# A change to a kernel

A Trainium2 kernel in Tile. Each change is traced through the code before it is run; then its result is given, and at the end why.

## The inputs

From the reference program:

~~~python
D_MODEL = 1024
BATCH = 1
SEQ = 512
DEPTH = 1
DEC_BATCH = 1
DEC_SEQ = 64
PAST_LEN = 512
CHUNK = 64
D_A = D_MODEL
D_B = D_MODEL
CONV_A_WIDTH = 3
CONV_B_WIDTH = 31
D_FF = 2816
D_IN = 3 * D_A + 2 * D_B + 2 * D_MODEL
EPS = 1e-6
kernel_name = "hybrid_streaming_conv_encoder_step"
_drawn_inputs = setup_inputs
def setup_inputs(seed: int = 0) -> dict:
    key = jax.random.key(seed)
    k = jax.random.split(key, 24)
    f32 = jnp.float32
    def nrm(kk, shape, scale):
        return jax.random.normal(kk, shape, f32) * scale
    def gain(kk, shape):
        return 1.0 + 0.02 * jax.random.normal(kk, shape, f32)
    L = DEPTH
    return {
        "x_prompt": nrm(k[0], (BATCH, SEQ, D_MODEL), 1.0),
        "x_sample": nrm(k[1], (DEC_BATCH, DEC_SEQ, D_MODEL), 1.0),
        "cache_conv_a": nrm(k[2], (L, DEC_BATCH, CONV_A_WIDTH - 1, D_A), 1.0),
        "cache_conv_b": nrm(k[3], (L, DEC_BATCH, CONV_B_WIDTH - 1, D_B), 1.0),
        "ffn1_norm": gain(k[4], (L, D_MODEL)),
        "ffn1_w_gate_up": nrm(k[5], (L, D_MODEL, 2 * D_FF), D_MODEL ** -0.5),
        "ffn1_w_down": nrm(k[6], (L, D_FF, D_MODEL), D_FF ** -0.5),
        "mix_norm": gain(k[7], (L, D_MODEL)),
        "w_in": nrm(k[8], (L, D_MODEL, D_IN), D_MODEL ** -0.5),
        "conv_a_w": nrm(k[9], (L, CONV_A_WIDTH, D_A), CONV_A_WIDTH ** -0.5),
        "conv_b_w": nrm(k[10], (L, CONV_B_WIDTH, D_B), CONV_B_WIDTH ** -0.5),
        "conv_b_bias": nrm(k[11], (L, D_B), 0.02),
        "conv_b_ln_g": gain(k[12], (L, D_B)),
        "conv_b_ln_b": nrm(k[13], (L, D_B), 0.02),
        "w_a_out": nrm(k[14], (L, D_A, D_MODEL), D_A ** -0.5),
        "w_b_out": nrm(k[15], (L, D_B, D_MODEL), D_B ** -0.5),
        "w_out": nrm(k[16], (L, D_MODEL, D_MODEL), D_MODEL ** -0.5),
        "ffn2_norm": gain(k[17], (L, D_MODEL)),
        "ffn2_w_gate_up": nrm(k[18], (L, D_MODEL, 2 * D_FF), D_MODEL ** -0.5),
        "ffn2_w_down": nrm(k[19], (L, D_FF, D_MODEL), D_FF ** -0.5),
        "final_norm": gain(k[20], (D_MODEL,)),
    }
def setup_inputs(seed=0):
    import zlib
    import numpy as np
    out = dict(_drawn_inputs(seed))
    spreads = {}
    factors = {'ffn1_norm': 4.79,
     'conv_b_bias': 5.01,
     'conv_b_ln_g': 46.387,
     'conv_b_ln_b': 45.075,
     'ffn2_norm': 8.0,
     'final_norm': 8.704,
     'cache_conv_a': 5.662}
    for name, (base, spread) in spreads.items():
        noise = np.random.default_rng([zlib.crc32(name.encode()), seed]).standard_normal(out[name].shape)
        drawn = base * np.exp(spread * noise) if base else spread * noise
        out[name] = __import__('jax').numpy.asarray(drawn.astype(out[name].dtype))
    for name, factor in factors.items():
        out[name] = (out[name] * factor).astype(out[name].dtype)
    return out
~~~

## The kernel

This version passes the check below.

~~~python
from contextlib import ExitStack, contextmanager
import concourse.bass as bass
import concourse.tile as tile
from concourse import mybir
from concourse._compat import with_exitstack
F32 = mybir.dt.float32
F32R = mybir.dt.float32r
I32 = mybir.dt.int32
AF = mybir.ActivationFunctionType
ALU = mybir.AluOpType
P = 128
D = 1024
KT = D // P
DFF = 2816
FT = DFF // P
SEQ = 512
DSEQ = 64
T = SEQ + DSEQ
H = T // 2
EPS = 1e-6
WA, WB = 3, 31
HA, HB = WA - 1, WB - 1
LA = HA + SEQ + HA + DSEQ
LB = HB + SEQ + HB + DSEQ
R_N1, R_NM, R_N2, R_NF = 0, 1, 2, 3
R_CA = 4
R_CB = R_CA + WA
R_BIAS = R_CB + WB
R_LG, R_LB = R_BIAS + 1, R_BIAS + 2
R_HA = R_LB + 1
R_HB = R_HA + HA
NPAR = R_HB + HB
NHIST = 2 * HB + 2 * HA
GROUPS = (range(0, FT // 2), range(FT // 2, FT))
LATE = range(5, KT)
FIRST_KS = (1, 3, 4)
FIRST_AT = (1, 3)
WARM = 10
POOL_TAPS = 11
@with_exitstack
def tile_encoder_step(
    ctx: ExitStack,
    tc: tile.TileContext,
    x, params, ffn1_gu, ffn1_dn, w_in, w_a_out, w_b_out, w_out, ffn2_gu, ffn2_dn,
    y, hist,
):
    nc = tc.nc
    cpool = ctx.enter_context(tc.tile_pool(name="cpool", bufs=1))
    wraw = ctx.enter_context(tc.tile_pool(name="wraw", bufs=3))
    wsp = ctx.enter_context(tc.tile_pool(name="wsp", bufs=3))
    act = ctx.enter_context(tc.tile_pool(name="act", bufs=38))
    conv = ctx.enter_context(tc.tile_pool(name="conv", bufs=KT))
    tmp = ctx.enter_context(tc.tile_pool(name="tmp", bufs=4))
    rpool = ctx.enter_context(tc.tile_pool(name="rpool", bufs=1))
    mmps = ctx.enter_context(tc.tile_pool(name="mmps", bufs=3, space=bass.MemoryType.PSUM))
    auxps = ctx.enter_context(tc.tile_pool(name="auxps", bufs=2, space=bass.MemoryType.PSUM))
    uid = [0]
    def nm(s):
        uid[0] += 1
        return f"{s}_{uid[0]}"
    def atile(dt=F32, n=T):
        return act.tile([P, LB], dt, tag="act", name=nm("act"))[:, :n]
    def ctile():
        return conv.tile([P, T], F32, tag="c", name=nm("c"))
    def ttile():
        return tmp.tile([P, T], F32, tag="tmp", name=nm("tmp"))
    def psum2():
        return mmps.tile([P, 2, 512], F32, tag="mm", name=nm("mm"))
    def halves(ap):
        return ap.rearrange("p (s n) -> p s n", s=2)
    def half(ap, s):
        return ap[:, s * H : (s + 1) * H]
    @contextmanager
    def background():
        at = tc.cur_priority
        tc.cur_priority = at + 1_000_000
        yield
        tc.cur_priority = at
    ones = cpool.tile([P, P], F32, tag="ones", name="ones")
    nc.gpsimd.memset(ones, 1.0)
    ones_r = cpool.tile([P, P], F32R, tag="ones_r", name="ones_r")
    eps = cpool.tile([P, 1], F32, tag="eps", name="eps")
    nc.gpsimd.memset(eps, EPS)
    prm_src = params.rearrange("p (r j) -> p r j", j=KT)
    gains = cpool.tile([P, R_CA, KT], F32, tag="gains", name="gains")
    nc.scalar.dma_start(gains, prm_src[:, :R_CA, :])
    prm = cpool.tile([P, NPAR - R_CA, KT], F32, tag="prm", name="prm")
    hst = cpool.tile([P, KT, NHIST], F32, tag="hst", name="hst")
    X = [cpool.tile([P, T], F32, tag=f"x{j}", name=f"x{j}") for j in range(KT)]
    def table(func):
        t = cpool.tile([P, 1], F32, tag="table", name=nm("table"))
        nc.scalar.activation(t, eps, func)
    table(AF.Silu)
    nc.scalar.copy(ones_r, ones)
    warm = auxps.tile([P, 512], F32, tag="aux", name="warm")
    for _ in range(WARM):
        nc.tensor.matmul(warm[:, :P], ones, ones, start=True, stop=True)
    def par(j, r, n=1):
        return gains[:, r : r + n, j] if r < R_CA else prm[:, r - R_CA : r - R_CA + n, j]
    class Stream:
        def __init__(self, ahead):
            self.src, self.ready, self.ahead, self.done = [], {}, ahead, 0
        def add(self, w, row0, k, col0, eng="dve", kept=False):
            ap = w[0, row0 : row0 + k * P, col0 : col0 + P].rearrange("(k p) n -> p k n", p=P)
            self.src.append((ap, k, eng, kept))
            return len(self.src) - 1
        def prep(self):
            n = self.done
            self.done += 1
            ap, k, eng, kept = self.src[n]
            raw = wraw.tile([P, KT, P], F32, tag="raw", name=nm("raw"))[:, :k, :]
            nc.sync.dma_start(raw, ap)
            if kept:
                hi, lo = (atile(F32R, k * P).rearrange("p (k n) -> p k n", n=P) for _ in range(2))
            else:
                hi, lo = (
                    wsp.tile([P, KT, P], F32R, tag=t, name=nm(t))[:, :k, :] for t in ("whi", "wlo")
                )
            nc.scalar.copy(hi, raw)
            e = nc.gpsimd if eng == "pool" else nc.vector
            e.tensor_tensor(lo, raw, hi.bitcast(F32), op=ALU.subtract)
            self.ready[n] = (hi, lo)
        def get(self, n):
            while self.done < min(len(self.src), n + 1 + self.ahead):
                self.prep()
            return self.ready.pop(n)
    ws = Stream(2)
    plan = {}
    def plan_tile(name, w, row0, ks, col0, **how):
        plan[name] = []
        for k in ks:
            plan[name].append(ws.add(w, row0, k, col0, **how))
            row0 += k * P
    FIRST = [("f1", "g", 0), ("f1", "u", 0), ("f1", "g", 1)]
    def gu_col(part, i):
        return i * P + (DFF if part == "u" else 0)
    def plan_ffn(f, gu, dn):
        for g, grp in enumerate(GROUPS):
            for i in grp:
                for part in "gu":
                    if (f, part, i) not in plan:
                        plan_tile((f, part, i), gu, 0, (KT,), gu_col(part, i))
            for j in range(KT):
                kept = f == "f2" and g == 1 and j in LATE
                plan_tile(
                    (f, "d", g, j), dn, grp[0] * P, (4, 4, 3) if kept else (6, 5), j * P, kept=kept
                )
    for name in FIRST:
        plan[name] = []
    row = 0
    for k in FIRST_KS:
        for name in FIRST:
            plan[name].append(ws.add(ffn1_gu, row, k, gu_col(*name[1:]), kept=True))
        row += k * P
    plan_ffn("f1", ffn1_gu, ffn1_dn)
    for j in range(KT):
        for b in (4, 3):
            plan_tile(("p", b, j), w_in, 0, (KT,), b * D + j * P)
    for j in range(KT):
        for b in (1, 2, 0):
            plan_tile(("p", b, j), w_in, 0, (KT,), b * D + j * P)
    for j in range(KT):
        plan_tile(("p", 5, j), w_in, 0, (KT,), 5 * D + j * P)
        plan_tile(("ya", j), w_a_out, 0, (KT,), j * P)
    for j in range(KT):
        plan_tile(("p", 6, j), w_in, 0, (KT,), 6 * D + j * P)
    for j in range(KT):
        plan_tile(("yb", j), w_b_out, 0, (KT,), j * P)
    for j in range(KT):
        plan_tile(("o", j), w_out, 0, (KT,), j * P)
    plan_ffn("f2", ffn2_gu, ffn2_dn)
    def mm(ps, w, kk, xs, first, last, parts=(0, 1)):
        (whi, wlo), (xh, xl) = w, xs
        for n, (a, b) in enumerate(((whi, xh), (whi, xl), (wlo, xh))):
            for s in parts:
                nc.tensor.matmul(
                    ps[:, s, :H], a[:, kk, :], half(b, s),
                    start=first and n == 0, stop=last and n == 2,
                )
    def chunks(name):
        got = []
        for n in plan[name]:
            w = ws.get(n)
            got += [(w, kk) for kk in range(ws.src[n][1])]
        return got
    early = {}
    def product(name, xs):
        if name in early:
            return early.pop(name)[:, :, :H]
        ps = psum2()
        k = 0
        for n in plan[name]:
            w = ws.get(n)
            for kk in range(ws.src[n][1]):
                mm(ps, w, kk, xs[k], k == 0, k == len(xs) - 1)
                k += 1
        return ps[:, :, :H]
    def split(v):
        hi, lo = atile(F32R), atile(F32R)
        nc.scalar.copy(hi, v)
        nc.vector.tensor_tensor(lo, v, hi.bitcast(F32), op=ALU.subtract)
        return hi, lo
    def split_scaled(v, g):
        hi, lo = atile(F32R), atile(F32R)
        nc.scalar.activation(hi, v, AF.Copy, scale=g)
        nc.vector.scalar_tensor_tensor(lo, v, g, hi.bitcast(F32), op0=ALU.mult, op1=ALU.subtract)
        return hi, lo
    class Sum:
        def __init__(self):
            self.acc = rpool.tile([P, T], F32, tag="acc", name=nm("acc"), bufs=2)
            self.n, self.last = 0, None
        def out(self):
            self.n += 1
            if self.n == 1:
                return self.acc
            self.last = ttile()
            return self.last
        def add(self, e):
            if 1 < self.n < KT:
                e.tensor_tensor(self.acc, self.acc, self.last, op=ALU.add)
        def square(self, v, adds, by=None):
            if by is nc.gpsimd:
                by.tensor_tensor(self.out(), v, v, op=ALU.mult)
            else:
                nc.scalar.activation(self.out(), v, AF.Square)
            self.add(adds)
        def plain(self, v):
            self.n += 1
            if self.n == 1:
                nc.gpsimd.tensor_copy(self.acc, v)
            elif self.n < KT:
                nc.gpsimd.tensor_tensor(self.acc, self.acc, v, op=ALU.add)
            else:
                self.last = v
        def total(self, s):
            p = auxps.tile([P, 512], F32, tag="aux", name=nm("aux"))[:, :H]
            nc.tensor.matmul(p, ones, half(self.acc, s), start=True, stop=False)
            nc.tensor.matmul(p, ones, half(self.last, s), start=False, stop=True)
            return p
    def rsqrt(out, a, scr):
        nc.vector.tensor_scalar(
            out.bitcast(I32), a.bitcast(I32), -0.5, 1597463007.0, op0=ALU.mult, op1=ALU.add
        )
        for _ in range(3):
            nc.vector.scalar_tensor_tensor(scr, out, -0.5, out, op0=ALU.mult, op1=ALU.mult)
            nc.vector.tensor_tensor(scr, scr, a, op=ALU.mult)
            nc.vector.scalar_tensor_tensor(out, scr, 1.5, out, op0=ALU.add, op1=ALU.mult)
    def rstd(total, parts=(0, 1)):
        a = ttile()
        r = rpool.tile([P, T], F32, tag="r", name=nm("r"), bufs=2)
        for s in parts:
            nc.vector.tensor_scalar(
                half(a, s), total.total(s), 1.0 / D, EPS, op0=ALU.mult, op1=ALU.add
            )
        span = slice(parts[0] * H, (parts[-1] + 1) * H)
        rsqrt(r[:, span], a[:, span], ttile()[:, span])
        return r
    ss = Sum()
    xg = []
    for j in range(KT):
        nc.sync.dma_start(X[j], x[j * P : (j + 1) * P, :])
        if j == 0:
            for _ in FIRST:
                ws.prep()
        xg.append(split_scaled(X[j], par(j, R_N1)))
        if j in FIRST_AT:
            for _ in FIRST:
                ws.prep()
    nc.sync.dma_start(prm, prm_src[:, R_CA:, :])
    for j in range(KT):
        ss.square(X[j], nc.vector, nc.scalar if j % 2 else nc.gpsimd)
    first = {name: psum2() for name in FIRST}
    firstw = {}
    for name in FIRST:
        firstw[name] = []
        for n in plan[name]:
            w = ws.ready.pop(n)
            firstw[name] += [(w, kk) for kk in range(ws.src[n][1])]
    for k in range(KT):
        if k == 5:
            R1 = rstd(ss)
        for name in FIRST:
            w, kk = firstw[name][k]
            mm(first[name], w, kk, xg[k], k == 0, k == KT - 1)
    early.update(first)
    def update(j, ps):
        nc.vector.scalar_tensor_tensor(halves(X[j]), ps, 0.5, halves(X[j]), op0=ALU.mult, op1=ALU.add)
    def ffn(f, xg, sums, finish, R=None):
        for g, grp in enumerate(GROUPS):
            hs = []
            for i in grp:
                t = ttile()
                ps = product((f, "g", i), xg)
                if R is None:
                    R = rstd(sums)
                nc.vector.tensor_tensor(halves(t), ps, halves(R), op=ALU.mult)
                nc.scalar.activation(t, t, AF.Silu)
                nc.gpsimd.tensor_tensor(t, t, R, op=ALU.mult)
                ps = product((f, "u", i), xg)
                nc.vector.tensor_tensor(halves(t), ps, halves(t), op=ALU.mult)
                hs.append(split(t))
            if g == 0:
                for j in range(KT):
                    update(j, product((f, "d", g, j), hs))
            else:
                finish(hs)
    def finish1(hs):
        for j in range(KT):
            update(j, product(("f1", "d", 1, j), hs))
            nxg.append(split_scaled(X[j], par(j, R_NM)))
            nss.square(X[j], nc.gpsimd)
    nss, nxg = Sum(), []
    ffn("f1", xg, ss, finish1, R1)
    ss, xg = nss, nxg
    def gated(name, xs, t, dst, h):
        ps = product(name, xs)
        for d0, s, n0, n in ((h, 0, 0, H), (h + H, 1, 0, SEQ - H), (2 * h + SEQ, 1, SEQ - H, DSEQ)):
            nc.vector.tensor_tensor(
                dst[:, d0 : d0 + n], ps[:, s, n0 : n0 + n], t[:, s * H + n0 : s * H + n0 + n],
                op=ALU.mult,
            )
    def history(dst, h, j, r_h, col):
        nc.gpsimd.memset(dst[:, :h], 0.0)
        nc.gpsimd.tensor_copy(dst[:, h + SEQ : 2 * h + SEQ], par(j, r_h, h))
    def keep_history(src, h, length, j, col):
        nc.gpsimd.tensor_copy(hst[:, j, col : col + h], src[:, SEQ : SEQ + h])
        nc.gpsimd.tensor_copy(hst[:, j, col + h : col + 2 * h], src[:, length - h : length])
    lnsum = Sum()
    R = None
    C = []
    pool_taps, dve_taps = [], []
    def taps_of(j, G):
        N = LB - HB
        w = []
        def tap(k):
            gk, t = G[:, k : k + N], par(j, R_CB + k)
            n = k - POOL_TAPS
            if k == 0:
                w.append(conv.tile([P, LB], F32, tag="wp", name=nm("wp"), bufs=2)[:, :N])
                nc.scalar.activation(w[0], gk, AF.Identity, scale=t, bias=par(j, R_BIAS))
            elif n < 0:
                v = conv.tile([P, LB], F32, tag="pt", name=nm("pt"), bufs=2)[:, :N]
                nc.scalar.activation(v, gk, AF.Copy, scale=t)
                nc.gpsimd.tensor_tensor(w[0], w[0], v, op=ALU.add)
            elif n < 2:
                w.append(conv.tile([P, LB], F32, tag="w", name=nm("w"), bufs=2)[:, :N])
                if n == 0:
                    nc.vector.scalar_tensor_tensor(w[1], gk, t, w[0], op0=ALU.mult, op1=ALU.add)
                else:
                    nc.vector.tensor_scalar(w[2], gk, t, None, op0=ALU.mult)
            else:
                v = w[1 + n % 2]
                nc.vector.scalar_tensor_tensor(v, gk, t, v, op0=ALU.mult, op1=ALU.add)
        def total():
            c = ctile()
            for o, i, n in ((0, 0, SEQ), (SEQ, HB + SEQ, DSEQ)):
                nc.vector.tensor_tensor(
                    c[:, o : o + n], w[1][:, i : i + n], w[2][:, i : i + n], op=ALU.add
                )
            lnsum.plain(c)
            C.append(c)
        for k in range(WB):
            (pool_taps if k < POOL_TAPS else dve_taps).append((j, lambda k=k: tap(k)))
        dve_taps.append((j, total))
    def fill(dve=4, pool=3):
        for _ in range(min(pool, len(pool_taps))):
            pool_taps.pop(0)[1]()
        for _ in range(min(dve, len(dve_taps))):
            if pool_taps and pool_taps[0][0] <= dve_taps[0][0]:
                break
            dve_taps.pop(0)[1]()
    for j in range(KT):
        t = ttile()
        ps = product(("p", 4, j), xg)
        if R is None:
            R = rstd(ss)
        nc.vector.tensor_tensor(halves(t), ps, halves(R), op=ALU.mult)
        nc.scalar.activation(t, t, AF.Sigmoid)
        nc.gpsimd.tensor_tensor(t, t, R, op=ALU.mult)
        fill()
        G = atile(F32, LB)
        history(G, HB, j, R_HB, 0)
        gated(("p", 3, j), xg, t, G, HB)
        keep_history(G, HB, LB, j, 0)
        taps_of(j, G)
        fill()
    R2 = rpool.tile([P, T], F32, tag="r2", name="r2")
    nc.gpsimd.tensor_tensor(R2, R, R, op=ALU.mult)
    AB = []
    for j in range(KT):
        t = ttile()
        ps = product(("p", 1, j), xg)
        nc.vector.tensor_tensor(halves(t), ps, halves(R2), op=ALU.mult)
        fill()
        G = atile(F32, LA)
        history(G, HA, j, R_HA, 2 * HB)
        gated(("p", 2, j), xg, t, G, HA)
        keep_history(G, HA, LA, j, 2 * HB)
        N = LA - HA
        w = atile(F32, N)
        nc.scalar.activation(w, G[:, 0:N], AF.Copy, scale=par(j, R_CA))
        for k in range(1, WA):
            nc.vector.scalar_tensor_tensor(
                w, G[:, k : k + N], par(j, R_CA + k), w, op0=ALU.mult, op1=ALU.add
            )
        fill()
        ps = product(("p", 0, j), xg)
        a = ttile()
        nc.vector.tensor_tensor(halves(a), ps, halves(R), op=ALU.mult)
        for o, i, n in ((0, 0, SEQ), (SEQ, HA + SEQ, DSEQ)):
            nc.vector.tensor_tensor(a[:, o : o + n], a[:, o : o + n], w[:, i : i + n], op=ALU.mult)
        AB.append(split(a))
        fill()
    nc.scalar.dma_start(hist.rearrange("(j p) n -> p j n", p=P), hst)
    M, SGB, BA = [], [], []
    def center():
        mu = ttile()
        for s in range(2):
            nc.scalar.mul(half(mu, s), lnsum.total(s), 1.0 / D)
        var = Sum()
        for j in range(KT):
            nc.vector.tensor_tensor(C[j], C[j], mu, op=ALU.subtract)
            var.square(C[j], nc.vector if j % 2 else nc.gpsimd)
        return var
    def swish(j, RL):
        nc.vector.tensor_tensor(C[j], C[j], RL, op=ALU.mult)
        t = ttile()
        nc.scalar.activation(t, C[j], AF.Sigmoid, scale=par(j, R_LG), bias=par(j, R_LB))
        nc.vector.tensor_scalar(C[j], C[j], par(j, R_LG), par(j, R_LB), op0=ALU.mult, op1=ALU.add)
        nc.vector.tensor_tensor(t, t, C[j], op=ALU.mult)
        BA.append(split(t))
    for j in range(KT):
        fill(6)
        if j == KT - 1:
            fill(len(dve_taps), len(pool_taps))
            var = center()
        t = ttile()
        ps = product(("p", 5, j), xg)
        nc.vector.tensor_tensor(halves(t), ps, halves(R), op=ALU.mult)
        nc.scalar.activation(t, t, AF.Sigmoid)
        ps = product(("ya", j), AB)
        if j < KT - 2:
            m = atile()
        else:
            m = conv.tile([P, LB], F32, tag="w", name=nm("w"), bufs=2)[:, :T]
        nc.vector.tensor_tensor(halves(m), ps, halves(t), op=ALU.mult)
        M.append(m)
        fill(6)
    for j in range(KT):
        if j == 2:
            RL = rstd(var)
        sg = atile()
        ps = product(("p", 6, j), xg)
        nc.vector.tensor_tensor(halves(sg), ps, halves(R), op=ALU.mult)
        nc.scalar.activation(sg, sg, AF.Sigmoid)
        SGB.append(sg)
        if j >= 3:
            swish(j - 3, RL)
    for j in range(KT - 3, KT):
        swish(j, RL)
    MS = []
    for j in range(KT):
        ps = product(("yb", j), BA)
        nc.vector.tensor_tensor(halves(SGB[j]), ps, halves(SGB[j]), op=ALU.mult)
        nc.vector.tensor_tensor(M[j], M[j], SGB[j], op=ALU.add)
        MS.append(split(M[j]))
    ss = Sum()
    xg = []
    for j in range(KT):
        ps = product(("o", j), MS)
        nc.vector.tensor_tensor(halves(X[j]), ps, halves(X[j]), op=ALU.add)
        xg.append(split_scaled(X[j], par(j, R_N2)))
        ss.square(X[j], nc.gpsimd)
    def finish2(hs):
        fsum = Sum()
        for j in range(LATE[0]):
            update(j, product(("f2", "d", 1, j), hs))
            fsum.square(X[j], nc.gpsimd)
        late = {}
        ydst = y.rearrange("(q a p) t -> q p a t", a=2, p=P)
        for s in range(2):
            fsum.n = LATE[0]
            for j in LATE:
                if s == 0:
                    late[j] = chunks(("f2", "d", 1, j))
                ps = psum2()
                for k, (w, kk) in enumerate(late[j]):
                    mm(ps, w, kk, hs[k], k == 0, k == len(hs) - 1, parts=(s,))
                xj = half(X[j], s)
                nc.vector.scalar_tensor_tensor(xj, ps[:, s, :H], 0.5, xj, op0=ALU.mult, op1=ALU.add)
                sq = half(fsum.out(), s)
                nc.scalar.activation(sq, xj, AF.Square)
                if j < KT - 1:
                    nc.gpsimd.tensor_tensor(half(fsum.acc, s), half(fsum.acc, s), sq, op=ALU.add)
            ys = []
            for q in range(KT // 2):
                yt = atile()
                for a in range(2):
                    nc.scalar.activation(
                        half(yt, a), half(X[2 * q + a], s), AF.Copy, scale=par(2 * q + a, R_NF)
                    )
                ys.append(yt)
            RF = half(rstd(fsum, (s,)), s)
            for q, yt in enumerate(ys):
                e = nc.gpsimd if q == 1 else nc.vector
                for a in range(2):
                    e.tensor_tensor(half(yt, a), half(yt, a), RF, op=ALU.mult)
                d = nc.scalar if q % 2 else nc.sync
                d.dma_start(ydst[q, :, :, s * H : (s + 1) * H], halves(yt))
    ffn("f2", xg, ss, finish2)
_WEIGHTS = [
    'ffn1_w_gate_up', 'ffn1_w_down', 'w_in', 'w_a_out', 'w_b_out', 'w_out', 'ffn2_w_gate_up',
    'ffn2_w_down',
]
def kernel(**inputs):
    import numpy as _np
    import concourse.bacc as _bacc
    import concourse.tile as _tile
    from concourse import mybir as _mybir
    from concourse.bass_utils import run_bass_kernel_spmd as _run
    def rows(name):
        return _np.asarray(inputs[name]).reshape(-1, D)
    x = _np.ascontiguousarray(_np.concatenate([rows('x_prompt'), rows('x_sample')]).T)
    params = _np.concatenate([rows(n) for n in (
        'ffn1_norm', 'mix_norm', 'ffn2_norm', 'final_norm', 'conv_a_w', 'conv_b_w', 'conv_b_bias',
        'conv_b_ln_g', 'conv_b_ln_b', 'cache_conv_a', 'cache_conv_b')])
    params = _np.ascontiguousarray(
        params.reshape(NPAR, KT, P).transpose(2, 0, 1)).reshape(P, NPAR * KT)
    nc = _bacc.Bacc("TRN2", target_bir_lowering=False, num_devices=1)
    arrays, args = {}, []
    given = {'x': x, 'params': params}
    given.update((n, _np.ascontiguousarray(inputs[n])) for n in _WEIGHTS)
    for name, a in given.items():
        arrays[f"in_{name}_dram"] = a
        args.append(nc.dram_tensor(f"in_{name}_dram", a.shape, _mybir.dt.from_np(a.dtype), kind="ExternalInput").ap())
    for name, shape in (("y", (D, T)), ("hist", (D, NHIST))):
        args.append(nc.dram_tensor(f"out_{name}_dram", shape, F32, kind="ExternalOutput").ap())
    with _tile.TileContext(nc) as tc:
        tile_encoder_step(tc, *args)
    r = _run(nc, [arrays], core_ids=[0]).results[0]
    y = _np.ascontiguousarray(r["out_y_dram"].T)
    hist = _np.ascontiguousarray(r["out_hist_dram"].T)[None, None]
    b, a = 2 * HB, 2 * HB + HA
    return (
        y[None, :SEQ], y[None, SEQ:],
        hist[:, :, b:a], hist[:, :, :HB], hist[:, :, a:], hist[:, :, HB:b],
    )
~~~

## The check

Each version is built for the chip and then run in the instruction-level simulator with its race detector on. The run must end, and the outputs must be finite and agree with the reference within bounds. A version can fail by a data race, a semaphore race, a deadlock, NaN or inf, wrong values, a read of memory that it has not written, or a refusal by the build. The simulator fills memory that was never written with NaN and refuses most reads of bytes that still belong to an earlier tile. Tile gives a tile its slot at its first write; tiles of one tag take their slots in the order in which the code first writes them, while other ready work may be reordered; a deadlock over slots is found when the kernel is built. The race detector takes semaphore waits and drains, with what follows from them, as order. Queue order serves between TensorE's matmuls and transposes, except in the row-tile case below; on another engine it does not order a compute instruction's write after an earlier compute instruction's read, whatever the distance. It also counts as data races, when nothing orders them, two engines on one PSUM bank and 32-partition quadrant, reads included; two matmuls from different row tiles of one tiling mode into one bank and quadrant; and two Pool instructions in which different Q7 cores both read or both write the same 16 partitions, the cores being counted from each operand's start partition. A wait on an engine's compute instruction covers its earlier compute instructions. Most reads of SBUF or PSUM bytes last written under another tensor's name are refused, padding included.

## Change 1, to the kernel above

~~~diff
--- before.py
+++ after.py
@@ -1,4 +1,4 @@
-from contextlib import ExitStack, contextmanager
+from contextlib import ExitStack
 import concourse.bass as bass
 import concourse.tile as tile
 from concourse import mybir
@@ -37,6 +37,14 @@
 FIRST_AT = (1, 3)
 WARM = 10
 POOL_TAPS = 11
+class Ordered:
+    def __init__(self, tc, engine):
+        self.tc, self.engine = tc, engine
+    def __getattr__(self, op):
+        fn = getattr(self.engine, op)
+        def call(*args, **kwargs):
+            return self.tc.keep_in_program_order(fn(*args, **kwargs))
+        return call
 @with_exitstack
 def tile_encoder_step(
     ctx: ExitStack,
@@ -45,6 +53,9 @@
     y, hist,
 ):
     nc = tc.nc
+    pe, dve, sca, pool = (
+        Ordered(tc, e) for e in (nc.tensor, nc.vector, nc.scalar, nc.gpsimd)
+    )
     cpool = ctx.enter_context(tc.tile_pool(name="cpool", bufs=1))
     wraw = ctx.enter_context(tc.tile_pool(name="wraw", bufs=3))
     wsp = ctx.enter_context(tc.tile_pool(name="wsp", bufs=3))
@@ -70,31 +81,25 @@
         return ap.rearrange("p (s n) -> p s n", s=2)
     def half(ap, s):
         return ap[:, s * H : (s + 1) * H]
-    @contextmanager
-    def background():
-        at = tc.cur_priority
-        tc.cur_priority = at + 1_000_000
-        yield
-        tc.cur_priority = at
     ones = cpool.tile([P, P], F32, tag="ones", name="ones")
-    nc.gpsimd.memset(ones, 1.0)
+    pool.memset(ones, 1.0)
     ones_r = cpool.tile([P, P], F32R, tag="ones_r", name="ones_r")
     eps = cpool.tile([P, 1], F32, tag="eps", name="eps")
-    nc.gpsimd.memset(eps, EPS)
+    pool.memset(eps, EPS)
     prm_src = params.rearrange("p (r j) -> p r j", j=KT)
     gains = cpool.tile([P, R_CA, KT], F32, tag="gains", name="gains")
-    nc.scalar.dma_start(gains, prm_src[:, :R_CA, :])
+    sca.dma_start(gains, prm_src[:, :R_CA, :])
     prm = cpool.tile([P, NPAR - R_CA, KT], F32, tag="prm", name="prm")
     hst = cpool.tile([P, KT, NHIST], F32, tag="hst", name="hst")
     X = [cpool.tile([P, T], F32, tag=f"x{j}", name=f"x{j}") for j in range(KT)]
     def table(func):
         t = cpool.tile([P, 1], F32, tag="table", name=nm("table"))
-        nc.scalar.activation(t, eps, func)
+        sca.activation(t, eps, func)
     table(AF.Silu)
-    nc.scalar.copy(ones_r, ones)
+    sca.copy(ones_r, ones)
     warm = auxps.tile([P, 512], F32, tag="aux", name="warm")
     for _ in range(WARM):
-        nc.tensor.matmul(warm[:, :P], ones, ones, start=True, stop=True)
+        pe.matmul(warm[:, :P], ones, ones, start=True, stop=True)
     def par(j, r, n=1):
         return gains[:, r : r + n, j] if r < R_CA else prm[:, r - R_CA : r - R_CA + n, j]
     class Stream:
@@ -116,8 +121,8 @@
                 hi, lo = (
                     wsp.tile([P, KT, P], F32R, tag=t, name=nm(t))[:, :k, :] for t in ("whi", "wlo")
                 )
-            nc.scalar.copy(hi, raw)
-            e = nc.gpsimd if eng == "pool" else nc.vector
+            sca.copy(hi, raw)
+            e = pool if eng == "pool" else dve
             e.tensor_tensor(lo, raw, hi.bitcast(F32), op=ALU.subtract)
             self.ready[n] = (hi, lo)
         def get(self, n):
@@ -173,7 +178,7 @@
         (whi, wlo), (xh, xl) = w, xs
         for n, (a, b) in enumerate(((whi, xh), (whi, xl), (wlo, xh))):
             for s in parts:
-                nc.tensor.matmul(
+                pe.matmul(
                     ps[:, s, :H], a[:, kk, :], half(b, s),
                     start=first and n == 0, stop=last and n == 2,
                 )
@@ -197,13 +202,13 @@
         return ps[:, :, :H]
     def split(v):
         hi, lo = atile(F32R), atile(F32R)
-        nc.scalar.copy(hi, v)
-        nc.vector.tensor_tensor(lo, v, hi.bitcast(F32), op=ALU.subtract)
+        sca.copy(hi, v)
+        dve.tensor_tensor(lo, v, hi.bitcast(F32), op=ALU.subtract)
         return hi, lo
     def split_scaled(v, g):
         hi, lo = atile(F32R), atile(F32R)
-        nc.scalar.activation(hi, v, AF.Copy, scale=g)
-        nc.vector.scalar_tensor_tensor(lo, v, g, hi.bitcast(F32), op0=ALU.mult, op1=ALU.subtract)
+        sca.activation(hi, v, AF.Copy, scale=g)
+        dve.scalar_tensor_tensor(lo, v, g, hi.bitcast(F32), op0=ALU.mult, op1=ALU.subtract)
         return hi, lo
     class Sum:
         def __init__(self):
@@ -219,37 +224,37 @@
             if 1 < self.n < KT:
                 e.tensor_tensor(self.acc, self.acc, self.last, op=ALU.add)
         def square(self, v, adds, by=None):
-            if by is nc.gpsimd:
+            if by is pool:
                 by.tensor_tensor(self.out(), v, v, op=ALU.mult)
             else:
-                nc.scalar.activation(self.out(), v, AF.Square)
+                sca.activation(self.out(), v, AF.Square)
             self.add(adds)
         def plain(self, v):
             self.n += 1
             if self.n == 1:
-                nc.gpsimd.tensor_copy(self.acc, v)
+                pool.tensor_copy(self.acc, v)
             elif self.n < KT:
-                nc.gpsimd.tensor_tensor(self.acc, self.acc, v, op=ALU.add)
+                pool.tensor_tensor(self.acc, self.acc, v, op=ALU.add)
             else:
                 self.last = v
         def total(self, s):
             p = auxps.tile([P, 512], F32, tag="aux", name=nm("aux"))[:, :H]
-            nc.tensor.matmul(p, ones, half(self.acc, s), start=True, stop=False)
-            nc.tensor.matmul(p, ones, half(self.last, s), start=False, stop=True)
+            pe.matmul(p, ones, half(self.acc, s), start=True, stop=False)
+            pe.matmul(p, ones, half(self.last, s), start=False, stop=True)
             return p
     def rsqrt(out, a, scr):
-        nc.vector.tensor_scalar(
+        dve.tensor_scalar(
             out.bitcast(I32), a.bitcast(I32), -0.5, 1597463007.0, op0=ALU.mult, op1=ALU.add
         )
         for _ in range(3):
-            nc.vector.scalar_tensor_tensor(scr, out, -0.5, out, op0=ALU.mult, op1=ALU.mult)
-            nc.vector.tensor_tensor(scr, scr, a, op=ALU.mult)
-            nc.vector.scalar_tensor_tensor(out, scr, 1.5, out, op0=ALU.add, op1=ALU.mult)
+            dve.scalar_tensor_tensor(scr, out, -0.5, out, op0=ALU.mult, op1=ALU.mult)
+            dve.tensor_tensor(scr, scr, a, op=ALU.mult)
+            dve.scalar_tensor_tensor(out, scr, 1.5, out, op0=ALU.add, op1=ALU.mult)
     def rstd(total, parts=(0, 1)):
         a = ttile()
         r = rpool.tile([P, T], F32, tag="r", name=nm("r"), bufs=2)
         for s in parts:
-            nc.vector.tensor_scalar(
+            dve.tensor_scalar(
                 half(a, s), total.total(s), 1.0 / D, EPS, op0=ALU.mult, op1=ALU.add
             )
         span = slice(parts[0] * H, (parts[-1] + 1) * H)
@@ -266,9 +271,10 @@
         if j in FIRST_AT:
             for _ in FIRST:
                 ws.prep()
+        if j % 2:
+            for i in (j - 1, j):
+                ss.square(X[i], dve, sca if i % 2 else pool)
     nc.sync.dma_start(prm, prm_src[:, R_CA:, :])
-    for j in range(KT):
-        ss.square(X[j], nc.vector, nc.scalar if j % 2 else nc.gpsimd)
     first = {name: psum2() for name in FIRST}
     firstw = {}
     for name in FIRST:
@@ -284,7 +290,7 @@
             mm(first[name], w, kk, xg[k], k == 0, k == KT - 1)
     early.update(first)
     def update(j, ps):
-        nc.vector.scalar_tensor_tensor(halves(X[j]), ps, 0.5, halves(X[j]), op0=ALU.mult, op1=ALU.add)
+        dve.scalar_tensor_tensor(halves(X[j]), ps, 0.5, halves(X[j]), op0=ALU.mult, op1=ALU.add)
     def ffn(f, xg, sums, finish, R=None):
         for g, grp in enumerate(GROUPS):
             hs = []
@@ -293,11 +299,11 @@
                 ps = product((f, "g", i), xg)
                 if R is None:
                     R = rstd(sums)
-                nc.vector.tensor_tensor(halves(t), ps, halves(R), op=ALU.mult)
-                nc.scalar.activation(t, t, AF.Silu)
-                nc.gpsimd.tensor_tensor(t, t, R, op=ALU.mult)
+                dve.tensor_tensor(halves(t), ps, halves(R), op=ALU.mult)
+                sca.activation(t, t, AF.Silu)
+                pool.tensor_tensor(t, t, R, op=ALU.mult)
                 ps = product((f, "u", i), xg)
-                nc.vector.tensor_tensor(halves(t), ps, halves(t), op=ALU.mult)
+                dve.tensor_tensor(halves(t), ps, halves(t), op=ALU.mult)
                 hs.append(split(t))
             if g == 0:
                 for j in range(KT):
@@ -308,23 +314,23 @@
         for j in range(KT):
             update(j, product(("f1", "d", 1, j), hs))
             nxg.append(split_scaled(X[j], par(j, R_NM)))
-            nss.square(X[j], nc.gpsimd)
+            nss.square(X[j], pool)
     nss, nxg = Sum(), []
     ffn("f1", xg, ss, finish1, R1)
     ss, xg = nss, nxg
     def gated(name, xs, t, dst, h):
         ps = product(name, xs)
         for d0, s, n0, n in ((h, 0, 0, H), (h + H, 1, 0, SEQ - H), (2 * h + SEQ, 1, SEQ - H, DSEQ)):
-            nc.vector.tensor_tensor(
+            dve.tensor_tensor(
                 dst[:, d0 : d0 + n], ps[:, s, n0 : n0 + n], t[:, s * H + n0 : s * H + n0 + n],
                 op=ALU.mult,
             )
     def history(dst, h, j, r_h, col):
-        nc.gpsimd.memset(dst[:, :h], 0.0)
-        nc.gpsimd.tensor_copy(dst[:, h + SEQ : 2 * h + SEQ], par(j, r_h, h))
+        pool.memset(dst[:, :h], 0.0)
+        pool.tensor_copy(dst[:, h + SEQ : 2 * h + SEQ], par(j, r_h, h))
     def keep_history(src, h, length, j, col):
-        nc.gpsimd.tensor_copy(hst[:, j, col : col + h], src[:, SEQ : SEQ + h])
-        nc.gpsimd.tensor_copy(hst[:, j, col + h : col + 2 * h], src[:, length - h : length])
+        pool.tensor_copy(hst[:, j, col : col + h], src[:, SEQ : SEQ + h])
+        pool.tensor_copy(hst[:, j, col + h : col + 2 * h], src[:, length - h : length])
     lnsum = Sum()
     R = None
     C = []
@@ -337,24 +343,24 @@
             n = k - POOL_TAPS
             if k == 0:
                 w.append(conv.tile([P, LB], F32, tag="wp", name=nm("wp"), bufs=2)[:, :N])
-                nc.scalar.activation(w[0], gk, AF.Identity, scale=t, bias=par(j, R_BIAS))
+                sca.activation(w[0], gk, AF.Identity, scale=t, bias=par(j, R_BIAS))
             elif n < 0:
                 v = conv.tile([P, LB], F32, tag="pt", name=nm("pt"), bufs=2)[:, :N]
-                nc.scalar.activation(v, gk, AF.Copy, scale=t)
-                nc.gpsimd.tensor_tensor(w[0], w[0], v, op=ALU.add)
+                sca.activation(v, gk, AF.Copy, scale=t)
+                pool.tensor_tensor(w[0], w[0], v, op=ALU.add)
             elif n < 2:
                 w.append(conv.tile([P, LB], F32, tag="w", name=nm("w"), bufs=2)[:, :N])
                 if n == 0:
-                    nc.vector.scalar_tensor_tensor(w[1], gk, t, w[0], op0=ALU.mult, op1=ALU.add)
+                    dve.scalar_tensor_tensor(w[1], gk, t, w[0], op0=ALU.mult, op1=ALU.add)
                 else:
-                    nc.vector.tensor_scalar(w[2], gk, t, None, op0=ALU.mult)
+                    dve.tensor_scalar(w[2], gk, t, None, op0=ALU.mult)
             else:
                 v = w[1 + n % 2]
-                nc.vector.scalar_tensor_tensor(v, gk, t, v, op0=ALU.mult, op1=ALU.add)
+                dve.scalar_tensor_tensor(v, gk, t, v, op0=ALU.mult, op1=ALU.add)
         def total():
             c = ctile()
             for o, i, n in ((0, 0, SEQ), (SEQ, HB + SEQ, DSEQ)):
-                nc.vector.tensor_tensor(
+                dve.tensor_tensor(
                     c[:, o : o + n], w[1][:, i : i + n], w[2][:, i : i + n], op=ALU.add
                 )
             lnsum.plain(c)
@@ -362,10 +368,12 @@
         for k in range(WB):
             (pool_taps if k < POOL_TAPS else dve_taps).append((j, lambda k=k: tap(k)))
         dve_taps.append((j, total))
-    def fill(dve=4, pool=3):
-        for _ in range(min(pool, len(pool_taps))):
+    def fill(n_dve=4, n_pool=3):
+        for _ in range(min(n_pool, len(pool_taps))):
+            if dve_taps and pool_taps[0][0] > dve_taps[0][0] + 1:
+                break
             pool_taps.pop(0)[1]()
-        for _ in range(min(dve, len(dve_taps))):
+        for _ in range(min(n_dve, len(dve_taps))):
             if pool_taps and pool_taps[0][0] <= dve_taps[0][0]:
                 break
             dve_taps.pop(0)[1]()
@@ -374,9 +382,9 @@
         ps = product(("p", 4, j), xg)
         if R is None:
             R = rstd(ss)
-        nc.vector.tensor_tensor(halves(t), ps, halves(R), op=ALU.mult)
-        nc.scalar.activation(t, t, AF.Sigmoid)
-        nc.gpsimd.tensor_tensor(t, t, R, op=ALU.mult)
+        dve.tensor_tensor(halves(t), ps, halves(R), op=ALU.mult)
+        sca.activation(t, t, AF.Sigmoid)
+        pool.tensor_tensor(t, t, R, op=ALU.mult)
         fill()
         G = atile(F32, LB)
         history(G, HB, j, R_HB, 0)
@@ -385,12 +393,12 @@
         taps_of(j, G)
         fill()
     R2 = rpool.tile([P, T], F32, tag="r2", name="r2")
-    nc.gpsimd.tensor_tensor(R2, R, R, op=ALU.mult)
+    pool.tensor_tensor(R2, R, R, op=ALU.mult)
     AB = []
     for j in range(KT):
         t = ttile()
         ps = product(("p", 1, j), xg)
-        nc.vector.tensor_tensor(halves(t), ps, halves(R2), op=ALU.mult)
+        dve.tensor_tensor(halves(t), ps, halves(R2), op=ALU.mult)
         fill()
         G = atile(F32, LA)
         history(G, HA, j, R_HA, 2 * HB)
@@ -398,36 +406,36 @@
         keep_history(G, HA, LA, j, 2 * HB)
         N = LA - HA
         w = atile(F32, N)
-        nc.scalar.activation(w, G[:, 0:N], AF.Copy, scale=par(j, R_CA))
+        sca.activation(w, G[:, 0:N], AF.Copy, scale=par(j, R_CA))
         for k in range(1, WA):
-            nc.vector.scalar_tensor_tensor(
+            dve.scalar_tensor_tensor(
                 w, G[:, k : k + N], par(j, R_CA + k), w, op0=ALU.mult, op1=ALU.add
             )
         fill()
         ps = product(("p", 0, j), xg)
         a = ttile()
-        nc.vector.tensor_tensor(halves(a), ps, halves(R), op=ALU.mult)
+        dve.tensor_tensor(halves(a), ps, halves(R), op=ALU.mult)
         for o, i, n in ((0, 0, SEQ), (SEQ, HA + SEQ, DSEQ)):
-            nc.vector.tensor_tensor(a[:, o : o + n], a[:, o : o + n], w[:, i : i + n], op=ALU.mult)
+            dve.tensor_tensor(a[:, o : o + n], a[:, o : o + n], w[:, i : i + n], op=ALU.mult)
         AB.append(split(a))
         fill()
-    nc.scalar.dma_start(hist.rearrange("(j p) n -> p j n", p=P), hst)
+    sca.dma_start(hist.rearrange("(j p) n -> p j n", p=P), hst)
     M, SGB, BA = [], [], []
     def center():
         mu = ttile()
         for s in range(2):
-            nc.scalar.mul(half(mu, s), lnsum.total(s), 1.0 / D)
+            sca.mul(half(mu, s), lnsum.total(s), 1.0 / D)
         var = Sum()
         for j in range(KT):
-            nc.vector.tensor_tensor(C[j], C[j], mu, op=ALU.subtract)
-            var.square(C[j], nc.vector if j % 2 else nc.gpsimd)
+            dve.tensor_tensor(C[j], C[j], mu, op=ALU.subtract)
+            var.square(C[j], dve if j % 2 else pool)
         return var
     def swish(j, RL):
-        nc.vector.tensor_tensor(C[j], C[j], RL, op=ALU.mult)
+        dve.tensor_tensor(C[j], C[j], RL, op=ALU.mult)
         t = ttile()
-        nc.scalar.activation(t, C[j], AF.Sigmoid, scale=par(j, R_LG), bias=par(j, R_LB))
-        nc.vector.tensor_scalar(C[j], C[j], par(j, R_LG), par(j, R_LB), op0=ALU.mult, op1=ALU.add)
-        nc.vector.tensor_tensor(t, t, C[j], op=ALU.mult)
+        sca.activation(t, C[j], AF.Sigmoid, scale=par(j, R_LG), bias=par(j, R_LB))
+        dve.tensor_scalar(C[j], C[j], par(j, R_LG), par(j, R_LB), op0=ALU.mult, op1=ALU.add)
+        dve.tensor_tensor(t, t, C[j], op=ALU.mult)
         BA.append(split(t))
     for j in range(KT):
         fill(6)
@@ -436,14 +444,14 @@
             var = center()
         t = ttile()
         ps = product(("p", 5, j), xg)
-        nc.vector.tensor_tensor(halves(t), ps, halves(R), op=ALU.mult)
-        nc.scalar.activation(t, t, AF.Sigmoid)
+        dve.tensor_tensor(halves(t), ps, halves(R), op=ALU.mult)
+        sca.activation(t, t, AF.Sigmoid)
         ps = product(("ya", j), AB)
         if j < KT - 2:
             m = atile()
         else:
             m = conv.tile([P, LB], F32, tag="w", name=nm("w"), bufs=2)[:, :T]
-        nc.vector.tensor_tensor(halves(m), ps, halves(t), op=ALU.mult)
+        dve.tensor_tensor(halves(m), ps, halves(t), op=ALU.mult)
         M.append(m)
         fill(6)
     for j in range(KT):
@@ -451,8 +459,8 @@
             RL = rstd(var)
         sg = atile()
         ps = product(("p", 6, j), xg)
-        nc.vector.tensor_tensor(halves(sg), ps, halves(R), op=ALU.mult)
-        nc.scalar.activation(sg, sg, AF.Sigmoid)
+        dve.tensor_tensor(halves(sg), ps, halves(R), op=ALU.mult)
+        sca.activation(sg, sg, AF.Sigmoid)
         SGB.append(sg)
         if j >= 3:
             swish(j - 3, RL)
@@ -461,21 +469,21 @@
     MS = []
     for j in range(KT):
         ps = product(("yb", j), BA)
-        nc.vector.tensor_tensor(halves(SGB[j]), ps, halves(SGB[j]), op=ALU.mult)
-        nc.vector.tensor_tensor(M[j], M[j], SGB[j], op=ALU.add)
+        dve.tensor_tensor(halves(SGB[j]), ps, halves(SGB[j]), op=ALU.mult)
+        dve.tensor_tensor(M[j], M[j], SGB[j], op=ALU.add)
         MS.append(split(M[j]))
     ss = Sum()
     xg = []
     for j in range(KT):
         ps = product(("o", j), MS)
-        nc.vector.tensor_tensor(halves(X[j]), ps, halves(X[j]), op=ALU.add)
+        dve.tensor_tensor(halves(X[j]), ps, halves(X[j]), op=ALU.add)
         xg.append(split_scaled(X[j], par(j, R_N2)))
-        ss.square(X[j], nc.gpsimd)
+        ss.square(X[j], pool)
     def finish2(hs):
         fsum = Sum()
         for j in range(LATE[0]):
             update(j, product(("f2", "d", 1, j), hs))
-            fsum.square(X[j], nc.gpsimd)
+            fsum.square(X[j], pool)
         late = {}
         ydst = y.rearrange("(q a p) t -> q p a t", a=2, p=P)
         for s in range(2):
@@ -487,25 +495,25 @@
                 for k, (w, kk) in enumerate(late[j]):
                     mm(ps, w, kk, hs[k], k == 0, k == len(hs) - 1, parts=(s,))
                 xj = half(X[j], s)
-                nc.vector.scalar_tensor_tensor(xj, ps[:, s, :H], 0.5, xj, op0=ALU.mult, op1=ALU.add)
+                dve.scalar_tensor_tensor(xj, ps[:, s, :H], 0.5, xj, op0=ALU.mult, op1=ALU.add)
                 sq = half(fsum.out(), s)
-                nc.scalar.activation(sq, xj, AF.Square)
+                sca.activation(sq, xj, AF.Square)
                 if j < KT - 1:
-                    nc.gpsimd.tensor_tensor(half(fsum.acc, s), half(fsum.acc, s), sq, op=ALU.add)
+                    pool.tensor_tensor(half(fsum.acc, s), half(fsum.acc, s), sq, op=ALU.add)
             ys = []
             for q in range(KT // 2):
                 yt = atile()
                 for a in range(2):
-                    nc.scalar.activation(
+                    sca.activation(
                         half(yt, a), half(X[2 * q + a], s), AF.Copy, scale=par(2 * q + a, R_NF)
                     )
                 ys.append(yt)
             RF = half(rstd(fsum, (s,)), s)
             for q, yt in enumerate(ys):
-                e = nc.gpsimd if q == 1 else nc.vector
+                e = pool if q == 1 else dve
                 for a in range(2):
                     e.tensor_tensor(half(yt, a), half(yt, a), RF, op=ALU.mult)
-                d = nc.scalar if q % 2 else nc.sync
+                d = sca if q % 2 else nc.sync
                 d.dma_start(ydst[q, :, :, s * H : (s + 1) * H], halves(yt))
     ffn("f2", xg, ss, finish2)
 _WEIGHTS = [
~~~

### Trace

1. Hunks in order.
   - The import and `background` go (no caller is printed).
   - A class `Ordered` sends every result through `tc.keep_in_program_order`. `pe, dve, sca, pool` wrap the four engines, and `nc.sync` stays bare.
   - Nearly every hunk then only renames `nc.tensor/vector/scalar/gpsimd`, including `if by is pool`.
   - The input squares move into the X loop in pairs at odd `j` (tags `acc`, `tmp`).
   - `fill` gets renamed arguments and a new `break` on pool taps (tags `wp`, `pt`).
   - No `bufs`, shape or plan changes.

2. What do the wrappers do to scheduling? The body of `keep_in_program_order` is not printed. Its name and the class name say that each wrapped instruction stays behind the previous one on its engine. Operands and shapes do not change. The new risk is therefore slots: a first write may wait for a slot whose releasing reader comes later in program order on an in-order engine. Each tag has to fit by liveness in program order, unless a release can run without the tile that waits.

3. Name check. Is `fill`'s old parameter `dve` or `pool` still shadowing a wrapper? The parameters are now `n_dve, n_pool`, and the calls `fill(6)` and `fill(len(dve_taps), len(pool_taps))` are positional. `by is pool` compares with the same object that is passed as `sca if i % 2 else pool`. Both close.

4. Moved squares.
   - At j=1, squares 0 and 1 run: square 0 writes `acc`, square 1 writes a `tmp` tile and is added.
   - At j=7 the eighth square stays in `last`.
   - X[i] was loaded by `nc.sync.dma_start(X[j], ...)` earlier in the same loop.
   - At `R1 = rstd(ss)` the live `tmp` tiles are `last`, `a` and the scratch: 3 of 4. This fits.

5. Weight ring `whi/wlo`, 3 slots. `get(n)` prepares through n+2, so entry n+2 needs the slot of n-1. The matmuls of n-1 were written before `get(n)`, so the release lies earlier in program order. `raw` is read at once by `sca.copy` and the subtract. Both fit.

6. PSUM. `mm` has 3 slots. `first` holds three, and `early.pop` consumes g0 and u0 before the next `psum2()` is written for u1. Each later product is read by DVE right after it is made. `aux` has 2 and `total` is read immediately. Fits.

7. Convolution tags.
   - `wp` has 2. The new `break` stops pool taps whose channel exceeds the front DVE channel + 1, so at most two `w[0]` are live.
   - `pt` is read by the next Pool add.
   - `w` has 2: DVE finishes `total` of a channel before the next channel's taps.
   - Does `m` at j=6, which takes tag `w`, meet unfinished taps? There are 8 × 21 = 168 DVE entries. About 36 effective fills of 4 give about 144 by the end of the second projection loop. The remaining roughly 24 go in four fills of 6, ending near j=1 of the third loop. No tap tile is live at j=6.

8. Tag `act`, 38 slots, early phases.
   - Start: 9 kept chunks × 2 = 18, plus `xg` 16, is 34.
   - FFN1: `xg` 16 plus `hs` 11 × 2 = 22 is 38.
   - `finish1`: `xg` is dead, `hs` 22 plus `nxg` 14 is 36, and the last `nxg` pair is written after the last read of `hs`.
   - Second conv loop at j=7: 16 + 14 + G and w 2 + new split 2 + about 2 pending G, about 36.
   - Third loop at j=5: 16 + 16 + 6 = 38, with the G tiles gone.
   - p6 at j=7 before its swish: `xg` 16, M 6, SGB 7, BA 8 is 37, and the eighth SGB tile is written after the last read of `xg`. Then `xg` is dead and BA grows into its slots.
   - yb peaks near 32, and o at 30.
   - FFN2: 16 + 22 = 38.
   All fit in program order, some exactly.

9. `act` in `finish2`.
   - `hs` holds 22 tiles (`GROUPS` gives 11, and `split` allocates two each).
   - `plan_ffn` marks `kept = f == "f2" and g == 1 and j in LATE` with chunks `(4, 4, 3)`. `LATE = range(5, KT)` is j = 5, 6, 7, so 9 chunks × 2 = 18 tiles of tag `act`.
   - 22 + 18 = 40, against 38. The question is which tiles die before the ninth chunk is first written.

10. Run s=0.
   - `late[5]`, `late[6]`, `late[7]` come from `chunks`, and `late` is only filled `if s == 0`.
   - At s=1 the same `late[j]` tiles are read by `mm(..., parts=(s,))`, so no kept tile ends its life in s=0.
   - Each `hs[k]`, k = 0..10, is read both at s=0 and at s=1, up to j=7, so no `hs` tile ends there either.
   - After eight chunks (three for j=5, three for j=6, two for j=7): 22 + 16 = 38, full.
   - The ninth chunk's `sca.copy(hi, raw)` needs slot 39 and its DVE subtract slot 40.

11. Can something free one? The earliest release is a tile of `late[5]`, by the s=1, j=5 matmuls. When PE order was free, those matmuls could run ahead of the last rows of s=0, j=7: they read `late[5]` and `hs`, which are already there, and their PSUM slot comes back from the s=0, j=5 update. The 40 tiles could then fit 38 slots.
   Now they go through `pe.matmul`, so they stand behind s=0, j=7, k = 8..10. Those rows read the ninth chunk.

12. The cycle: `sca.copy` of chunk 9 waits for a slot. The slot waits for the s=1, j=5 matmuls. These wait in PE order for s=0, j=7, k=8, which waits for chunk 9. ACT order holds everything later too, since the j=7 `Square` and the `yt` copies follow. No other `act` tile is live to release: `xg` is already dead and not in the count, and the `yt` tiles come later.

13. Remaining places. Final `r` tiles use 2 slots with short lives. DMA on `sca` goes through the wrapper and reads finished tiles. No new PSUM sharing arises. Pool operands are all SBUF, as the Trainium skill's PSUM page requires of GpSimd. Nothing here is met before step 12.

14. Weighing. One fault was found: 40 `act` tiles live in program order against 38 slots in `finish2`, with PE no longer able to run s=1 early. If the order is kept as the call says, no schedule avoids it, and a slot cycle is found at build. The only doubt is the unseen body of `keep_in_program_order`. The forecast is a deadlock.

Verdict before the run: it deadlocks (chance of passing: 6 in 100).

### Result

The version deadlocked.

~~~text
DeadlockException: Deadlock detected!
Tile act_1405_13470 (needed by I-13472, InstTensorCopy from kernel.py::46) is waiting for a slot of tag 'act' of pool 'act' (bufs=38); all of that tag's slots are held by act_1230_11748, act_1231_11749, act_1241_11867, act_1242_11868, act_1252_11986, act_1253_11987, act_1263_12105, act_1264_12106, act_1274_12224, act_1275_12225, act_1285_12343, act_1286_12344, act_1296_12462, act_1297_12463, act_1307_12581, act_1308_12582, act_1318_12700, act_1319_12701, act_1329_12819, act_1330_12820, act_1340_12938, act_1341_12939, act_1376_13276, act_1377_13277, act_1379_13318, act_1380_13319, act_1383_1335 [cut]
If the tiles on a line above must be live at the same time, raise bufs= for their tag or give some of them another tag.
  line 546, in kernel: with _tile.TileContext(nc) as tc:
~~~

## Trying a fix

Steps 9 to 12 found this fault. `act_1405_13470`, needed by the copy I-13472, is likely the ninth kept chunk's `hi`. The eleven printed pairs from `act_1230_11748` to `act_1341_12939` are likely `hs`, and those from `act_1376_13276` on kept weights; the message is cut there.

~~~diff
--- before.py
+++ after.py
@@ -33,5 +33,5 @@
 NHIST = 2 * HB + 2 * HA
 GROUPS = (range(0, FT // 2), range(FT // 2, FT))
-LATE = range(5, KT)
+LATE = range(6, KT)
 FIRST_KS = (1, 3, 4)
 FIRST_AT = (1, 3)
~~~

Two late channels keep 6 chunks, or 12 tiles; with 22 of `hs` that is 34. The four `yt` tiles of s=0 come while all are live: exactly 38. Keeping three channels would come to 44 in program order, and six more slots of 2560 bytes hardly fit SBUF. Channel 5 takes the ordinary `update` and `square`, and `fsum.n` follows `LATE[0]`. The s=1 `yt` tiles follow the releases. The exact fit, or a hidden later slot cycle, is the risk. Chance of passing: 88 in 100.

The patched version passed the check.

The run confirms that the build no longer finds a slot cycle and that the outputs agree; the patched version was not run on a chip. It does not show which earlier order avoided the shortage. The figure of 44 for three channels counts the tiles live in program order, and the run does not show that as many slots are needed. The s = 1, j = 5 matmuls read no `yt` tile, so per-engine order alone does not put them behind the `yt` copies, and the tiles of `late[5]` could be freed for those copies. The patch cures the fault: in program order `act` peaks at 38 in `finish2`, and no order is added. It gives up the separate half passes for j = 5, whose down-projection now runs both halves together. `keep_in_program_order` stays on every wrapped call.

## Why change 1 failed

With the engines held by `keep_in_program_order`, a tag whose live tiles in program order fit its `bufs` needs no release to run early. Where they do not fit, the build deadlocks if every release that could free a slot depends, by data or by engine order, on the first write that waits for it. Here the s = 1 matmuls would free the slot, and on PE they stand behind s = 0 matmuls that read the ninth chunk. Before the change, plain `nc.tensor.matmul` calls left the scheduler free to run ready matmuls early, which likely protected these lines.

On a chip. The build stops while the instructions are being ordered, so no program exists and nothing reaches a chip.

The trace in hindsight. The forecast of a deadlock was right, and steps 9 to 12 decided it. With the four `yt` tiles of s = 0, which step 12 places later, the demand in program order would have reached 44. The cycle closes before them, at the ninth chunk.

Step 13 is false in "DMA on `sca` goes through the wrapper and reads finished tiles": `sca.dma_start(gains, ...)` writes a tile from DRAM. Nothing depends on it.

Step 2 rested on the unprinted body of `keep_in_program_order`; the deadlock bears out its reading. Step 11's account of how the earlier kernel escaped is an inference about reordering, not run separately.

To carry over. When a change pins engines to program order, count each tag's live tiles in that order. Where the count exceeds `bufs`, ask whether the release can run without the tile that waits. Look most closely where a loop's second pass rereads tiles kept from the first, since a matmul that could run early may now stand behind one that needs the waiting tile.
